# A change to a kernel

A Trainium2 kernel in Tile. Each change is traced through the code before it is run; then its result is given, and at the end why.

## The inputs

From the reference program:

~~~python
D_MODEL = 2048
BATCH = 1
SEQ = 256
DEPTH = 1
GLA_HEADS = 4
GLA_KEY_DIM = D_MODEL // 2
GLA_VAL_DIM = D_MODEL
GLA_HEAD_K = GLA_KEY_DIM // GLA_HEADS
GLA_HEAD_V = GLA_VAL_DIM // GLA_HEADS
GK_RANK = 16
GATE_LOGIT_NORMALIZER = 16.0
GLA_CHUNK = 64
DIFF_HEAD_DIM = 64
DIFF_HEADS = D_MODEL // (2 * DIFF_HEAD_DIM)
DIFF_QK_DIM = DIFF_HEADS * 2 * DIFF_HEAD_DIM
DIFF_VAL_DIM = DIFF_HEADS * 2 * DIFF_HEAD_DIM
Q_BLOCK = 128
SPLIT_SIZES = (
    GLA_KEY_DIM,
    GLA_KEY_DIM,
    GLA_VAL_DIM,
    GLA_VAL_DIM,
    GK_RANK,
    DIFF_QK_DIM,
    DIFF_QK_DIM,
    DIFF_VAL_DIM,
    DIFF_VAL_DIM,
    D_MODEL,
    D_MODEL,
)
N_IN = 4 * GLA_KEY_DIM // 2 + 2 * GLA_VAL_DIM + GK_RANK + 2 * DIFF_QK_DIM + 2 * DIFF_VAL_DIM + 2 * D_MODEL
EPS = 1e-6
kernel_name = "gla_diffattn_gated_hybrid"
_drawn_inputs = setup_inputs
def setup_inputs(seed: int = 0) -> dict:
    key = jax.random.key(seed)
    ks = jax.random.split(key, 13)
    f32 = jnp.float32
    x = jax.random.normal(ks[0], (BATCH, SEQ, D_MODEL), f32)
    pre_norm_g = 1.0 + 0.02 * jax.random.normal(ks[1], (DEPTH, D_MODEL), f32)
    post_norm_g = 1.0 + 0.02 * jax.random.normal(ks[2], (DEPTH, D_MODEL), f32)
    w_in = jax.random.normal(ks[3], (DEPTH, D_MODEL, N_IN), f32) * D_MODEL ** -0.5
    gla_gk_w2 = jax.random.normal(ks[4], (DEPTH, GK_RANK, GLA_KEY_DIM), f32) * GK_RANK ** -0.5
    gla_gk_b = 0.1 * jax.random.normal(ks[5], (DEPTH, GLA_KEY_DIM), f32)
    gla_norm_g = 1.0 + 0.02 * jax.random.normal(ks[6], (DEPTH, GLA_HEAD_V), f32)
    diff_lambda = 0.1 * jax.random.normal(ks[7], (DEPTH, 4, DIFF_HEAD_DIM), f32)
    diff_norm_g = 1.0 + 0.02 * jax.random.normal(ks[8], (DEPTH, 2 * DIFF_HEAD_DIM), f32)
    w_branch_a = jax.random.normal(ks[9], (DEPTH, GLA_VAL_DIM, D_MODEL), f32) * GLA_VAL_DIM ** -0.5
    w_branch_b = jax.random.normal(ks[10], (DEPTH, DIFF_VAL_DIM, D_MODEL), f32) * DIFF_VAL_DIM ** -0.5
    w_out = jax.random.normal(ks[11], (DEPTH, D_MODEL, D_MODEL), f32) * D_MODEL ** -0.5
    return {"x": x, "pre_norm_g": pre_norm_g, "post_norm_g": post_norm_g, "w_in": w_in,
            "gla_gk_w2": gla_gk_w2, "gla_gk_b": gla_gk_b, "gla_norm_g": gla_norm_g,
            "diff_lambda": diff_lambda, "diff_norm_g": diff_norm_g,
            "w_branch_a": w_branch_a, "w_branch_b": w_branch_b, "w_out": w_out}
def setup_inputs(seed=0):
    import zlib
    import numpy as np
    out = dict(_drawn_inputs(seed))
    spreads = {}
    factors = {}
    for name, (base, spread) in spreads.items():
        noise = np.random.default_rng([zlib.crc32(name.encode()), seed]).standard_normal(out[name].shape)
        drawn = base * np.exp(spread * noise) if base else spread * noise
        out[name] = __import__('jax').numpy.asarray(drawn.astype(out[name].dtype))
    for name, factor in factors.items():
        out[name] = (out[name] * factor).astype(out[name].dtype)
    return out
~~~

## The kernel

This version passes the check below.

~~~python
from contextlib import ExitStack
import concourse.bass as bass
from concourse import mybir
from concourse._compat import with_exitstack
F32 = mybir.dt.float32
F32R = mybir.dt.float32r
BF16 = mybir.dt.bfloat16
U8 = mybir.dt.uint8
AF = mybir.ActivationFunctionType
ALU = mybir.AluOpType
AX = mybir.AxisListType
P = 128
D = 2048
S = 256
KT = D // P
EPS = 1e-6
LAM_INIT = 0.2
LEVELS = (1, 2, 4, 8, 16, 32, 64)
VG = (416, 416, 416, 416, 400)
RANK = 16
AHEAD = 4
WARM = 8
def chunk_plan():
    plan = []
    at = 0
    for g, n in enumerate(VG):
        lr = RANK if g == 0 else 0
        plan.append((f"v{g}", "tok", "w_in", ([(6144, RANK)] if lr else []) + [(2048 + at, n - lr if lr else n)]))
        at += n - lr
    for hf in range(2):
        for name, base in (("k", 1024), ("q", 0)):
            for c in range(4):
                plan.append((f"{name}{hf}{c}", "chan", "w_in", [(base + 512 * hf + P * c, P)]))
    for g in range(4):
        plan.append((f"ag{g}", "tok", "w_in", [(4096 + 512 * g, 512)]))
    o = 6144 + RANK
    def heads(g):
        plan.append((f"dv{g}", "tok", "w_in", [(o + 4096 + 512 * g, 512)]))
        plan.append((f"bg{g}", "tok", "w_in", [(o + 6144 + 512 * g, 512)]))
        for pair in range(2):
            for n, name in enumerate(("dq", "dk")):
                for c in (2 * pair, 2 * pair + 1):
                    plan.append((f"{name}{g}{c}", "chan", "w_in", [(o + 2048 * n + 512 * g + P * c, P)]))
    def gate(br, f):
        plan.append((f"m{br}{f}", "chan", "w_in", [(o + 8192 + 2048 * br + P * f, P)]))
    def branch(br, f):
        plan.append((f"y{br}{f}", "chan", ("w_branch_a", "w_branch_b")[br], [(P * f, P)]))
    heads(0)
    heads(1)
    for f in range(KT):
        gate(0, f)
        branch(0, f)
    heads(2)
    heads(3)
    for f in range(KT):
        gate(1, f)
    for f in range(KT):
        branch(1, f)
    for g in range(4):
        plan.append((f"o{g}", "tok", "w_out", [(512 * g, 512)]))
    return plan
@with_exitstack
def hybrid_kernel(ctx: ExitStack, tc, xt, xn, preg, postg, w, w2, gkb, glag, lamv, diffg, ident_d, causal_d, lmask_d, out):
    nc = tc.nc
    pe, act, dve, pool, sp = nc.tensor, nc.scalar, nc.vector, nc.gpsimd, nc.sync
    const = ctx.enter_context(tc.tile_pool(name="const", bufs=1))
    wpool = ctx.enter_context(tc.tile_pool(name="wpool", bufs=3))
    big = ctx.enter_context(tc.tile_pool(name="big", bufs=32))
    small = ctx.enter_context(tc.tile_pool(name="small", bufs=2))
    psum = ctx.enter_context(tc.tile_pool(name="psum", bufs=4, space=bass.MemoryType.PSUM))
    count = [0]
    def u(shape, name, dtype=F32):
        count[0] += 1
        return big.tile(shape, dtype, tag="u", name=f"{name}_{count[0]}")
    def sm(shape, name, dtype=F32, bufs=2):
        count[0] += 1
        return small.tile(shape, dtype, tag=name, name=f"{name}_{count[0]}", bufs=bufs)
    def t2(shape, name):
        count[0] += 1
        return small.tile(shape, F32, tag="t2", name=f"{name}_{count[0]}", bufs=8)
    def ps(tag):
        count[0] += 1
        return psum.tile([P, 512], F32, tag=tag, name=f"{tag}_{count[0]}")
    def f32(ap):
        return ap.bitcast(F32)
    plan = chunk_plan()
    halves = []
    off = 0
    for key, kind, _, cols in plan:
        n = sum(c for _, c in cols)
        size = (4 if kind == "tok" else KT) * n
        for _ in range(KT // 4 if kind == "tok" else 1):
            halves += [(key, off, size, 0), (key, off, size, 1)]
            off += size * P
    ready = {}
    emitted = [0]
    raws = {}
    def emit_half():
        j = emitted[0]
        emitted[0] += 1
        key, at, size, h = halves[j]
        if h == 0:
            raws[at] = wpool.tile([P, 2048], F32, tag="raw", name=f"raw_{at}")
        raw = raws[at]
        src = w[at : at + P * size].rearrange("(p n) -> p n", p=P)
        n = size // 2
        fine = 2 if j == 0 else 1
        if h == 0:
            if j < 8:
                load_x(j)
            for a, b in ((0, n // 2), (n // 2, n), (n, size)) if j == 0 else ((0, n), (n, size)) if j < 8 else ((0, size),):
                sp.dma_start(raw[:, a:b], src[:, a:b])
            if j < 8:
                load_x(j + 1)
        if j < 8:
            prep_x(2 * j)
            if j:
                prep_x(2 * j + 1)
                square_x(j)
        if key == "o3" and j + 1 < len(halves):
            hi_t, lo_t = u([P, 1024], "keep", F32R), u([P, 1024], "keep", F32R)
        else:
            hi_t = wpool.tile([P, 1024], F32R, tag="hi", name=f"hi_{j}")
            lo_t = wpool.tile([P, 1024], F32R, tag="lo", name=f"lo_{j}")
        for i in range(fine):
            a, b = n * i // fine, n * (i + 1) // fine
            r = raw[:, n * h + a : n * h + b]
            act.activation(hi_t[:, a:b], r, AF.Copy)
            dve.tensor_tensor(out=lo_t[:, a:b], in0=r, in1=f32(hi_t[:, a:b]), op=ALU.subtract)
            if j == 0 and i == 0:
                prep_x(1)
                square_x(0)
        ready[j] = (key, hi_t, lo_t)
    used = [0]
    def take(key):
        j = used[0]
        used[0] += 1
        while emitted[0] < min(j + 1 + AHEAD, len(halves)):
            emit_half()
        name, hi, lo = ready.pop(j)
        assert name == key, (name, key)
        return hi, lo
    xh = [u([P, 4, S], "xh", F32R) for _ in range(4)]
    xl = [u([P, 4, S], "xl", F32R) for _ in range(4)]
    preg_s = const.tile([P, KT], F32, name="preg_s")
    pool.dma_start(preg_s, preg)
    act.preload_act_table_set("natural_log_exp_and_others")
    xraw = [u([P, 4, S], "xraw") for _ in range(4)]
    def load_x(i):
        sp.dma_start(xraw[i // 2][:, 2 * (i % 2) : 2 * (i % 2) + 2, :], xt[:, 2 * i : 2 * i + 2, :])
    def prep_x(kt):
        i, j = kt // 4, kt % 4
        src = xraw[i][:, j, :]
        g = preg_s[:, kt : kt + 1]
        hi = xh[i][:, j, :]
        act.activation(hi, src, AF.Copy, scale=g)
        dve.scalar_tensor_tensor(out=xl[i][:, j, :], in0=src, scalar=g, in1=f32(hi), op0=ALU.mult, op1=ALU.subtract)
    ssum = t2([P, 512], "ssum")
    def square_x(i):
        src = xraw[i // 2][:, 2 * (i % 2) : 2 * (i % 2) + 2, :].rearrange("p a t -> p (a t)")
        t = t2([P, 512], "xsq") if i else ssum
        act.activation(t, src, AF.Square)
        if i:
            pool.tensor_tensor(out=ssum, in0=ssum, in1=t, op=ALU.add)
    ident = const.tile([P, P], F32, name="ident")
    causal = const.tile([P, 3, P], F32, name="causal")
    lmask = const.tile([P, len(LEVELS) + 2, S], U8, name="lmask")
    w2_raw = u([P, 1024], "w2_raw")
    w2_s = u([P, 1024], "w2_s", F32R)
    pool.memset(w2_raw, 0.0)
    gkb_s = const.tile([P, 8], F32, name="gkb_s")
    glag_s = const.tile([P, 4], F32, name="glag_s")
    diffg_s = const.tile([P, 1], F32, name="diffg_s")
    lam_s = sm([P, 4, 64], "lam_s", bufs=1)
    def load_constants():
        for i in range(4):
            sp.dma_start(w2_raw[32 * i : 32 * i + RANK, :], w2)
        sp.dma_start(ident, ident_d)
        for t, src in ((gkb_s, gkb), (glag_s, glag), (diffg_s, diffg), (causal, causal_d)):
            sp.dma_start(t, src)
        sp.dma_start(lam_s, lamv.partition_broadcast(P))
        yield
        for n in range(0, len(LEVELS) + 2, 4):
            m = min(4, len(LEVELS) + 2 - n)
            t = u([P, 4, S], "lmask")
            sp.dma_start(t[:, :m, :], lmask_d[:, n : n + m, :])
            pool.tensor_copy(lmask[:, n : n + m, :], t[:, :m, :])
            yield
    ones = const.tile([P, P], F32, name="ones")
    dve.memset(ones, 1.0)
    warm = ps("bg")
    for _ in range(WARM):
        pe.matmul(warm[:, :P], ones, ones, start=True, stop=True)
    rstd = const.tile([P, 2], F32, name="rstd")
    half_rstd = const.tile([P, 2], F32, name="half_rstd")
    rstd_bc = const.tile([P, S], F32, name="rstd_bc")
    neg_lam = const.tile([P, 1], F32, name="neg_lam")
    neg_half = const.tile([P, 8], F32, name="neg_half")
    pool.memset(neg_half, -0.5)
    def rsqrt(dst, src):
        pool.tensor_tensor(out=dst, in0=src, in1=neg_half[:, : src.free_size()], op=ALU.pow)
    def norm():
        bank = ps("bg")
        for b in range(2):
            for i in range(2):
                c = S * i + P * b
                pe.matmul(bank[:, 2 * b : 2 * b + 2], ssum[:, c : c + P], ones[:, :2], start=i == 0, stop=i == 1)
        tot = sm([P, 2], "ssq2", bufs=1)
        dve.tensor_scalar(out=tot, in0=bank[:, :4].rearrange("p (b i) -> p b i", b=2)[:, :, 0], scalar1=1.0 / D, scalar2=EPS, op0=ALU.mult, op1=ALU.add)
        rsqrt(rstd, tot)
        dve.tensor_scalar(out=half_rstd, in0=rstd, scalar1=0.5, scalar2=None, op0=ALU.mult)
    def norm_row():
        bank = ps("bg")
        for b in range(2):
            diag = sm([P, P], "diag")
            dve.tensor_scalar(out=diag, in0=ident, scalar1=rstd[:, b : b + 1], scalar2=None, op0=ALU.mult)
            pe.matmul(bank[:, P * b : P * b + P], ones, diag, start=True, stop=True)
        dve.tensor_copy(rstd_bc, bank[:, :S])
    def lam():
        prod = sm([P, 2, 64], "lamp", bufs=1)
        for i in range(2):
            dve.tensor_tensor(out=prod[:, i, :], in0=lam_s[:, 2 * i, :], in1=lam_s[:, 2 * i + 1, :], op=ALU.mult)
        dots = sm([P, 2], "lamd", bufs=1)
        dve.tensor_reduce(out=dots, in_=prod, op=ALU.add, axis=AX.X)
        act.activation(dots, dots, AF.Exp)
        dve.tensor_scalar(out=neg_lam, in0=dots[:, 1:2], scalar1=dots[:, 0:1], scalar2=-LAM_INIT, op0=ALU.subtract, op1=ALU.add)
        dve.tensor_scalar(out=diffg_s, in0=diffg_s, scalar1=1.0 - LAM_INIT, scalar2=None, op0=ALU.mult)
    def x_ops(kt):
        return xh[kt // 4][:, kt % 4, :], xl[kt // 4][:, kt % 4, :]
    tasks = []
    DONE = object()
    latest = [None]
    def pump(n=1):
        with tc.issue_after(latest[0]):
            for task in tasks[:n]:
                if next(task, DONE) is DONE:
                    tasks.remove(task)
    def product(out, pairs, first, last):
        for n, (lhs, rhs) in enumerate(pairs):
            i = pe.matmul(out, lhs, rhs, start=first and n == 0, stop=last and n == len(pairs) - 1)
        return i.ins
    def token_major(key, n, ops, step=1):
        banks = [ps("mm"), ps("mm")]
        for q in range(8):
            hi, lo = take(key)
            for j in range(2):
                kt = 2 * q + j
                wh, wl = hi[:, n * j : n * j + n], lo[:, n * j : n * j + n]
                ah, al = ops(kt)
                for b in range(2):
                    t = slice(P * b, P * b + P)
                    latest[0] = product(banks[b][:, :n], ((ah[:, t], wh), (ah[:, t], wl), (al[:, t], wh)), kt == 0, kt == KT - 1)
            if q % 2:
                pump(step)
        return banks
    def channel_major(key, ops):
        o = ps("mm")[:, :S]
        for h in range(2):
            hi, lo = take(key)
            for j in range(8):
                kt = 8 * h + j
                wh, wl = hi[:, P * j : P * j + P], lo[:, P * j : P * j + P]
                ah, al = ops(kt)
                latest[0] = product(o, ((wh, ah), (wh, al), (wl, ah)), kt == 0, kt == KT - 1)
        return o
    def gate(bank, b, dst):
        t = t2([P, 512], "tanh")
        act.activation(t, bank, AF.Tanh, scale=half_rstd[:, b : b + 1])
        dve.scalar_tensor_tensor(out=dst, in0=t, scalar=1.0, in1=bank, op0=ALU.add, op1=ALU.mult)
    def split_out(bank, hi, lo, gain):
        act.activation(hi, bank, AF.Copy, scale=gain)
        dve.scalar_tensor_tensor(out=lo, in0=bank, scalar=gain, in1=f32(hi), op0=ALU.mult, op1=ALU.subtract)
    vh = [u([P, 2, 512], "vh", F32R) for _ in range(4)]
    vl = [u([P, 2, 512], "vl", F32R) for _ in range(4)]
    lr = const.tile([P, 2, P], F32, name="lr")
    pool.memset(lr, 0.0)
    gp = [u([P, 2, 4, P], "gp") for _ in range(2)]
    def forget_gate():
        bank = ps("bg")
        for b in range(2):
            pe.transpose(bank[:, P * b : P * b + P], lr[:, b, :], ident)
        top = t2([P, 512], "lrh").bitcast(F32R)
        lrt = sm([P, S], "lrt", F32R, bufs=1)
        act.activation(top[:, :S], bank[:, :S], AF.Copy)
        for i in (0, 64):
            act.activation(lrt[i : i + 32, :], bank[i : i + 32, :S], AF.Copy)
            r = slice(i + 32, i + 64)
            dve.tensor_tensor(out=lrt[r, :], in0=bank[r, :S], in1=f32(top[r, :S]), op=ALU.subtract)
        top = u([P, 1024], "w2h", F32R)
        r = slice(64, P)
        act.activation(w2_s[:64, :], w2_raw[:64, :], AF.Copy)
        act.activation(top[r, :], w2_raw[r, :], AF.Copy)
        dve.tensor_tensor(out=w2_s[r, :], in0=w2_raw[r, :], in1=f32(top[r, :]), op=ALU.subtract)
        yield
        for hf in range(2):
            for c in range(2):
                bank = ps("bg")
                for i in range(2):
                    ct = 4 * hf + 2 * c + i
                    o = bank[:, S * i : S * i + S]
                    pe.matmul(o, w2_s[:, P * ct : P * ct + P], lrt, start=True, stop=True)
                for i in range(2):
                    ct = 4 * hf + 2 * c + i
                    act.activation(gp[hf][:, :, 2 * c + i, :], bank[:, S * i : S * i + S].rearrange("p (b t) -> p b t", b=2), AF.Identity, bias=gkb_s[:, ct : ct + 1])
            yield
        e = [u([P, 1024], "e") for _ in range(2)]
        z = [t.rearrange("p b c t -> p (b c t)") for t in gp]
        for hf in range(2):
            act.activation(e[hf], z[hf], AF.Abs)
            yield
            act.activation(e[hf], e[hf], AF.Exp, scale=-1.0)
            yield
        for hf in range(2):
            act.activation(e[hf], e[hf], AF.Ln, bias=1.0)
        for hf in range(2):
            yield
            dve.scalar_tensor_tensor(out=z[hf], in0=z[hf], scalar=0.0, in1=e[hf], op0=ALU.min, op1=ALU.subtract)
    def evacuate(start, banks, n, lo):
        c0 = start
        while lo < n:
            h, c = c0 // 512, c0 % 512
            m = min(n - lo, 512 - c)
            for b in range(2):
                src, r = banks[b][:, lo : lo + m], rstd[:, b : b + 1]
                hi = vh[h][:, b, c : c + m]
                act.activation(hi, src, AF.Copy, scale=r)
                dve.scalar_tensor_tensor(out=vl[h][:, b, c : c + m], in0=src, scalar=r, in1=f32(hi), op0=ALU.mult, op1=ALU.subtract)
            lo += m
            c0 += m
    start = 0
    for g, n in enumerate(VG):
        if g == 1:
            tasks.append(load_constants())
        banks = token_major(f"v{g}", n, x_ops)
        if g == 0:
            norm()
            for b in range(2):
                for i in range(4):
                    act.activation(lr[:, b, 32 * i : 32 * i + RANK], banks[b][:, :RANK], AF.Copy, scale=rstd[:, b : b + 1])
            evacuate(0, banks, n, RANK)
            start = n - RANK
        else:
            evacuate(start, banks, n, 0)
            start += n
            if g == 2:
                with tc.issue_after(latest[0]):
                    norm_row()
                lam()
                tasks.append(forget_gate())
    att = [None, None]
    def view(t, off, *dims):
        base = t[:, 0:1] if len(t.shape) == 2 else t.rearrange("p a b c -> p (a b c)")[:, 0:1]
        return bass.AP(base.tensor, base.offset + off, [list(base.ap[0])] + [list(d) for d in dims])
    def gla_scores(hf, q, k):
        pre = gp[hf]
        suf = u([P, 2, 4, P], "suf")
        pool.memset(suf, 0.0)
        aall = u([P, 3, 2, P], "att")
        a = aall[:, :2]
        pool.memset(a, 0.0)
        bank = ps("bg")
        for b in range(2):
            for h in range(2):
                o = bank[:, P * (2 * b + h) : P * (2 * b + h) + P]
                for i in range(2):
                    pe.matmul(o, k[:, b, 2 * h + i, :], q[:, b, 2 * h + i, :], start=i == 0, stop=i == 1)
        dve.copy_predicated(a.rearrange("p b h t -> p (b h t)"), lmask[:, 7:9, :].rearrange("p a t -> p (a t)"), bank)
        yield
        for n, m in enumerate(LEVELS):
            segs = 256 // m
            late = ((512 - m, 2), (2 * m, segs), (1, m))
            early = ((512 + m, 2), (2 * m, segs), (1, m))
            xq = t2([P, 512], "xq")
            xk = t2([P, 512], "xk")
            xqv = xq.rearrange("p (b s m) -> p b s m", b=2, m=m)
            xkv = view(xk, 0, (m, 2), (2 * m, segs), (1, m))
            act.activation(xqv, view(pre, m, *late), AF.Exp, scale=1.0 / 16.0)
            dve.tensor_tensor(out=xqv, in0=xqv, in1=view(q, m, *late), op=ALU.mult)
            if m == 1:
                pool.tensor_copy(xkv, view(k, 0, *early))
            else:
                act.activation(xkv, view(suf, 0, *early), AF.Exp, scale=1.0 / 16.0)
                dve.tensor_tensor(out=xkv, in0=xkv, in1=view(k, 0, *early), op=ALU.mult)
            dve.tensor_tensor(out=view(suf, 0, *early), in0=view(suf, 0, *early), in1=view(pre, 2 * m - 1, (513 - 2 * m, 2), (2 * m, segs), (0, m)), op=ALU.add)
            dve.tensor_tensor(out=view(pre, m, *late), in0=view(pre, m, *late), in1=view(pre, m - 1, (513, 2), (2 * m, segs), (0, m)), op=ALU.add)
            yield
            bank = ps("bg")
            for h in range(2):
                o = bank[:, :S].rearrange("p (b h t) -> p b h t", b=2, h=2)[:, :, h, :]
                for i in range(2):
                    c = 2 * h + i
                    pe.matmul(o, xk[:, P * c : P * c + P], xq.rearrange("p (b c t) -> p b c t", b=2, c=4)[:, :, c, :], start=i == 0, stop=i == 1)
            dims = ((256 - m, 2), (2 * m, P // m), (1, m))
            dve.copy_predicated(view(aall, m, *dims), lmask[:, n, :].rearrange("p (b s m) -> p b s m", b=2, m=m), bank[:, :S].rearrange("p (b s m) -> p b s m", b=2, m=m))
            yield
        xq = t2([P, 512], "xq")
        xk = t2([P, 512], "xk")
        flat = "p c t -> p (c t)"
        act.activation(xq, pre[:, 1].rearrange(flat), AF.Exp, scale=1.0 / 16.0)
        dve.tensor_tensor(out=xq, in0=xq, in1=q[:, 1].rearrange(flat), op=ALU.mult)
        act.activation(xk, suf[:, 0].rearrange(flat), AF.Exp, scale=1.0 / 16.0)
        dve.tensor_tensor(out=xk, in0=xk, in1=k[:, 0].rearrange(flat), op=ALU.mult)
        yield
        bank = ps("bg")
        for h in range(2):
            for i in range(2):
                c = slice(P * (2 * h + i), P * (2 * h + i) + P)
                pe.matmul(bank[:, P * h : P * h + P], xk[:, c], xq[:, c], start=i == 0, stop=i == 1)
        act.activation(aall[:, 2].rearrange(flat), bank[:, :S], AF.Copy)
        ah, al = u([P, 3, 2, P], "ath", F32R), u([P, 3, 2, P], "atl", F32R)
        att[hf] = ah, al
        act.activation(ah, aall, AF.Copy)
        dve.tensor_tensor(out=al, in0=aall, in1=f32(ah), op=ALU.subtract)
        yield
    for hf in range(2):
        ts = {}
        for name in ("k", "q"):
            ts[name] = u([P, 2, 4, P], name)
            for c in range(4):
                o = channel_major(f"{name}{hf}{c}", x_ops).rearrange("p (b t) -> p b t", b=2)
                bc = rstd_bc.rearrange("p (b t) -> p b t", b=2)
                if name == "k":
                    dve.tensor_tensor(out=ts[name][:, :, c, :], in0=o, in1=bc, op=ALU.mult)
                else:
                    dve.scalar_tensor_tensor(out=ts[name][:, :, c, :], in0=o, scalar=1.0 / 16.0, in1=bc, op0=ALU.mult, op1=ALU.mult)
                pump(1)
        tasks.append(gla_scores(hf, ts["q"], ts["k"]))
    oah = [u([P, 2, 2, S], "oah", F32R) for _ in range(4)]
    oal = [u([P, 2, 2, S], "oal", F32R) for _ in range(4)]
    def gla_out(hf, gates):
        og = []
        for h in range(2):
            (ah, al), xh_, xl_ = att[hf], vh[2 * hf + h], vl[2 * hf + h]
            banks = [ps("bg"), ps("bg")]
            trio = lambda i, b: ((ah[:, i, h, :], xh_[:, b, :]), (ah[:, i, h, :], xl_[:, b, :]), (al[:, i, h, :], xh_[:, b, :]))
            product(banks[0], trio(0, 0), True, True)
            product(banks[1], trio(2, 0), True, False)
            product(banks[1], trio(1, 1), False, True)
            ssq = sm([P, 2], "gssq")
            junk = sm([P, 512], "junk", BF16, bufs=1)
            for b in range(2):
                act.activation(junk, banks[b], AF.Square, accum_out=ssq[:, b : b + 1])
            dve.tensor_scalar(out=ssq, in0=ssq, scalar1=1.0 / 512.0, scalar2=EPS, op0=ALU.mult, op1=ALU.add)
            rsqrt(ssq, ssq)
            dve.tensor_tensor(out=ssq, in0=ssq, in1=half_rstd, op=ALU.mult)
            o = gates[h]
            for b in range(2):
                dve.scalar_tensor_tensor(out=o[:, b, :], in0=banks[b], scalar=ssq[:, b : b + 1], in1=o[:, b, :], op0=ALU.mult, op1=ALU.mult)
            og.append(o)
            yield
        for j in range(4):
            bank = ps("bg")
            for h in range(2):
                for b in range(2):
                    pe.transpose(bank[:, P * (2 * h + b) : P * (2 * h + b) + P], og[h][:, b, P * j : P * j + P], ident)
            i = 2 * hf + j // 2
            hi = oah[i][:, j % 2].rearrange("p h t -> p (h t)")
            lo = oal[i][:, j % 2].rearrange("p h t -> p (h t)")
            split_out(bank, hi, lo, glag_s[:, j : j + 1])
            if j % 2:
                yield
    gates = []
    for g in range(4):
        banks = token_major(f"ag{g}", 512, x_ops)
        t = u([P, 2, 512], "ua")
        for b in range(2):
            gate(banks[b], b, t[:, b, :])
        gates.append(t)
        if g % 2:
            tasks.append(gla_out(g // 2, gates[g - 1 :]))
    obh, obl = [], []
    def diff_split(tq, tk):
        q2, kh, kl = u([P, 2, 2, S], "q2", F32R), u([P, 2, 2, S], "kh", F32R), u([P, 2, S], "kl", F32R)
        for m in range(2):
            own, other = slice(64 * m, 64 * m + 64), slice(64 - 64 * m, P - 64 * m)
            act.activation(q2[own, m], tq[own], AF.Copy)
            dve.tensor_tensor(out=q2[other, m], in0=tq[own], in1=f32(q2[own, m]), op=ALU.subtract)
            act.activation(kh[own, m], tk[own], AF.Copy)
            act.activation(kh[other, m], tk[own], AF.Copy)
            dve.tensor_tensor(out=kl[own], in0=tk[own], in1=f32(kh[own, m]), op=ALU.subtract)
        return q2, kh, kl
    def diff_pair(g, pair, tq, tk, vv, uu):
        oh, ol = obh[g], obl[g]
        q2, kh, kl = diff_split(tq, tk)
        cm = causal.rearrange("p a t -> p (a t)")
        cuts = ((0, P), (P, 3 * P))
        yield
        yield
        for h in (2 * pair, 2 * pair + 1):
            i2 = h % 2
            prob = [t2([P, 384], f"prob{m}") for m in range(2)]
            mx = sm([P, 4], "mx", bufs=3)
            z = sm([P, 4], "z", bufs=3)
            banks = [ps("bg"), ps("bg")]
            for b in range(2):
                lo, up = cuts[b]
                t, n = slice(P * b, P * b + P), up - lo
                for m in range(2):
                    pe.matmul(banks[m][:, lo:up], q2[:, m, i2, t], kh[:, m, i2, :n], start=True, stop=False)
                for m in range(2):
                    r = slice(64 * m, 64 * m + 64)
                    pe.matmul(banks[m][:, lo:up], q2[r, m, i2, t], kl[r, i2, :n], start=False, stop=True)
            for m in range(2):
                for b in range(2):
                    lo, up = cuts[b]
                    dve.tensor_tensor_reduce(out=prob[m][:, lo:up], in0=banks[m][:, lo:up], in1=cm[:, lo:up], scale=1.0, scalar=-3e38, op0=ALU.add, op1=ALU.max, accum_out=mx[:, 2 * m + b : 2 * m + b + 1])
            dve.tensor_scalar(out=mx, in0=mx, scalar1=-0.125, scalar2=None, op0=ALU.mult)
            for m in range(2):
                for b in range(2):
                    lo, up = cuts[b]
                    i = 2 * m + b
                    act.activation(prob[m][:, lo:up], prob[m][:, lo:up], AF.Exp, scale=0.125, bias=mx[:, i : i + 1], accum_out=z[:, i : i + 1])
            yield
            c = sm([P, 2], "c", bufs=2)
            dve.reciprocal(out=c, in_=z[:, 2:4])
            dve.scalar_tensor_tensor(out=c, in0=z[:, 0:2], scalar=neg_lam, in1=c, op0=ALU.mult, op1=ALU.mult)
            for b in range(2):
                lo, up = cuts[b]
                dve.scalar_tensor_tensor(out=prob[0][:, lo:up], in0=prob[1][:, lo:up], scalar=c[:, b : b + 1], in1=prob[0][:, lo:up], op0=ALU.mult, op1=ALU.add)
            yield
            bank = ps("bg")
            for i in range(3):
                pe.transpose(bank[:, P * i : P * i + P], prob[0][:, P * i : P * i + P], ident)
            wt = t2([P, 384], "wt")
            act.activation(wt, bank[:, :384], AF.Copy)
            yield
            if h % 2 == 0:
                og = t2([P, 2, 2, P], "ogb")
            bank = ps("bg")
            hv = slice(P * h, P * h + P)
            pe.matmul(bank[:, :P], wt[:, :P], vv[:, 0, hv], start=True, stop=True)
            pe.matmul(bank[:, P : 2 * P], wt[:, P : 2 * P], vv[:, 0, hv], start=True, stop=False)
            pe.matmul(bank[:, P : 2 * P], wt[:, 2 * P :], vv[:, 1, hv], start=False, stop=True)
            ssq = sm([P, 2], "dssq", bufs=2)
            junk = sm([P, P], "junkd", BF16, bufs=1)
            for b in range(2):
                act.activation(junk, bank[:, P * b : P * b + P], AF.Square, accum_out=ssq[:, b : b + 1])
            e = sm([P, 2], "de", bufs=2)
            dve.scalar_tensor_tensor(out=e, in0=z[:, 0:2], scalar=EPS, in1=z[:, 0:2], op0=ALU.mult, op1=ALU.mult)
            dve.scalar_tensor_tensor(out=e, in0=ssq, scalar=1.0 / 128.0, in1=e, op0=ALU.mult, op1=ALU.add)
            rsqrt(e, e)
            dve.tensor_tensor(out=e, in0=e, in1=half_rstd, op=ALU.mult)
            for b in range(2):
                dve.scalar_tensor_tensor(out=og[:, h % 2, b, :], in0=bank[:, P * b : P * b + P], scalar=e[:, b : b + 1], in1=uu[:, b, hv], op0=ALU.mult, op1=ALU.mult)
            yield
        bank = ps("bg")
        for i in range(2):
            for b in range(2):
                pe.transpose(bank[:, P * (2 * i + b) : P * (2 * i + b) + P], og[:, i, b, :], ident)
        hi = oh[:, 2 * pair : 2 * pair + 2, :].rearrange("p h t -> p (h t)")
        lo = ol[:, 2 * pair : 2 * pair + 2, :].rearrange("p h t -> p (h t)")
        split_out(bank, hi, lo, diffg_s)
        yield
    def diff_heads(g):
        banks = token_major(f"dv{g}", 512, x_ops)
        vv = u([P, 2, 512], "dv")
        for b in range(2):
            act.activation(vv[:, b, :], banks[b], AF.Copy, scale=rstd[:, b : b + 1])
        banks = token_major(f"bg{g}", 512, x_ops)
        uu = u([P, 2, 512], "ub")
        for b in range(2):
            gate(banks[b], b, uu[:, b, :])
        obh.append(u([P, 4, S], "obh", F32R))
        obl.append(u([P, 4, S], "obl", F32R))
        for pair in range(2):
            ts = []
            for name in ("dq", "dk"):
                t = t2([P, 2, S], name)
                for c in range(2):
                    o = channel_major(f"{name}{g}{2 * pair + c}", x_ops)
                    dve.tensor_tensor(out=t[:, c, :], in0=o, in1=rstd_bc, op=ALU.mult)
                    pump(1)
                ts.append(t)
            tasks.append(diff_pair(g, pair, ts[0], ts[1], vv, uu))
    def a_ops(kt):
        h, j = kt // 4, kt % 4
        i = 2 * (h // 2) + j // 2
        return oah[i][:, j % 2, h % 2, :], oal[i][:, j % 2, h % 2, :]
    def b_ops(kt):
        return obh[kt // 4][:, kt % 4, :], obl[kt // 4][:, kt % 4, :]
    def merge_gate(br, f, dst):
        o = channel_major(f"m{br}{f}", x_ops)
        dve.tensor_tensor(out=dst, in0=o, in1=rstd_bc, op=ALU.mult)
        act.activation(dst, dst, AF.Tanh, scale=0.5)
    diff_heads(0)
    diff_heads(1)
    part = [u([P, 4, S], "part") for _ in range(4)]
    for f in range(KT):
        t = sm([P, S], "mgate", bufs=3)
        merge_gate(0, f, t)
        pump(1)
        o = channel_major(f"y0{f}", a_ops)
        dve.scalar_tensor_tensor(out=part[f // 4][:, f % 4, :], in0=t, scalar=1.0, in1=o, op0=ALU.add, op1=ALU.mult)
        pump(1)
    diff_heads(2)
    diff_heads(3)
    gb = [u([P, 4, S], "gateb") for _ in range(4)]
    for f in range(KT):
        merge_gate(1, f, gb[f // 4][:, f % 4, :])
        pump(2)
    while tasks:
        pump()
    mh = [u([P, 4, S], "mh", F32R) for _ in range(4)]
    ml = [u([P, 4, S], "ml", F32R) for _ in range(4)]
    for f in range(KT):
        o = channel_major(f"y1{f}", b_ops)
        i, j = f // 4, f % 4
        t = gb[i][:, j, :]
        dve.scalar_tensor_tensor(out=t, in0=t, scalar=1.0, in1=o, op0=ALU.add, op1=ALU.mult)
        dve.tensor_tensor(out=t, in0=t, in1=part[i][:, j, :], op=ALU.add)
        hi = mh[i][:, j, :]
        act.activation(hi, t, AF.Copy, scale=0.5)
        dve.scalar_tensor_tensor(out=ml[i][:, j, :], in0=t, scalar=0.5, in1=f32(hi), op0=ALU.mult, op1=ALU.subtract)
    pg = [u([P, 1024], "pg") for _ in range(2)]
    for i in range(2):
        sp.dma_start(pg[i], postg[1024 * i : 1024 * i + 1024].partition_broadcast(P))
    xres = []
    for b in range(2):
        xres.append([])
        for i in range(2):
            t = u([P, 1024], "xres")
            sp.dma_start(t, xn[P * b : P * b + P, 1024 * i : 1024 * i + 1024])
            xres[b].append(t)
    yg = [[u([P, 1024], "yg") for _ in range(2)] for _ in range(2)]
    ssq = sm([P, 2, 5], "ossq", bufs=1)
    def m_ops(kt):
        return mh[kt // 4][:, kt % 4, :], ml[kt // 4][:, kt % 4, :]
    def square(b, bank, n, i):
        junk = sm([P, 512], "junk", BF16, bufs=1)
        act.activation(junk[:, :n], bank, AF.Square, accum_out=ssq[:, b, i : i + 1])
    def gain(b, bank, lo, n):
        c = slice(lo % 1024, lo % 1024 + n)
        dve.tensor_tensor(out=yg[b][lo // 1024][:, c], in0=bank, in1=pg[lo // 1024][:, c], op=ALU.mult)
    def subtotal(b, parts):
        r = sm([P, 1], "or", bufs=2)
        dve.tensor_reduce(out=r, in_=ssq[:, b, :parts], op=ALU.add, axis=AX.X)
        dve.tensor_scalar(out=r, in0=r, scalar1=1.0 / D, scalar2=EPS, op0=ALU.mult, op1=ALU.add)
        return r
    def last_part(b, bank, lo, n, i, r):
        square(b, bank, n, i)
        dve.scalar_tensor_tensor(out=r, in0=ssq[:, b, i : i + 1], scalar=1.0 / D, in1=r, op0=ALU.mult, op1=ALU.add)
        rsqrt(r, r)
        gain(b, bank, lo, n)
        for lo, up, mixed, queue in ((0, 512, False, sp), (512, 1024, False, act), (1024, 1536, False, sp), (1536, 2048, False, act)):
            c = slice(lo % 1024, lo % 1024 + up - lo)
            t, x = yg[b][lo // 1024][:, c], xres[b][lo // 1024][:, c]
            if mixed:
                act.activation(t, t, AF.Copy, scale=r)
                pool.tensor_tensor(out=t, in0=t, in1=x, op=ALU.add)
            else:
                dve.scalar_tensor_tensor(out=t, in0=t, scalar=r, in1=x, op0=ALU.mult, op1=ALU.add)
            queue.dma_start(out[P * b : P * b + P, lo:up], t)
    for g in range(3):
        banks = token_major(f"o{g}", 512, m_ops)
        for b in range(2):
            square(b, banks[b], 512, g)
            gain(b, banks[b], 512 * g, 512)
    bank = ps("mm")
    kept = []
    for q in range(8):
        kept.append(take("o3"))
        for j in range(2):
            wh, wl = (t[:, 512 * j : 512 * j + 512] for t in kept[q])
            ah, al = (t[:, :P] for t in m_ops(2 * q + j))
            product(bank, ((ah, wh), (ah, wl), (al, wh)), q + j == 0, q == 7 and j == 1)
    last_part(0, bank, 1536, 512, 3, subtotal(0, 3))
    for c in range(2):
        bank = ps("mm")
        for kt in range(KT):
            lo = 512 * (kt % 2) + 256 * c
            wh, wl = (t[:, lo : lo + 256] for t in kept[kt // 2])
            ah, al = (t[:, P:] for t in m_ops(kt))
            product(bank[:, :256], ((ah, wh), (ah, wl), (al, wh)), kt == 0, kt == KT - 1)
        if c == 0:
            square(1, bank[:, :256], 256, 3)
            gain(1, bank[:, :256], 1536, 256)
            r = subtotal(1, 4)
        else:
            last_part(1, bank[:, :256], 1792, 256, 4, r)
def kernel(**inputs):
    import numpy as np
    import concourse.bacc as bacc
    import concourse.tile as tile
    from concourse.bass_utils import run_bass_kernel_spmd
    a = {n: np.asarray(x) for n, x in inputs.items()}
    f = np.float32
    flip = lambda t: np.concatenate([t[:P], t[P:][::-1]], axis=0)
    x = flip(a["x"][0])
    mats = {n: a[n][0] for n in ("w_in", "w_branch_a", "w_branch_b", "w_out")}
    pieces = []
    for _, kind, src, cols in chunk_plan():
        m = np.concatenate([mats[src][:, c : c + n] for c, n in cols], axis=1) if len(cols) > 1 else mats[src][:, cols[0][0] : cols[0][0] + cols[0][1]]
        n = m.shape[1]
        t = m.reshape(KT, P, n).transpose(1, 0, 2)
        for q in range(4) if kind == "tok" else (None,):
            s = t if q is None else t[:, 4 * q : 4 * q + 4]
            pieces.append(np.ascontiguousarray(s).reshape(-1))
    w = np.concatenate(pieces)
    i = np.arange(P)
    low = i[None, :] <= i[:, None]
    causal = np.stack([np.where(low, 0.0, -1e30), np.zeros((P, P)), np.where(low.T, 0.0, -1e30)], axis=1).astype(f)
    lmask = np.zeros((P, len(LEVELS) + 2, S), f)
    for n, m in enumerate(LEVELS):
        for b in range(2):
            for c, t in enumerate(t for t in range(P) if (t // m) % 2 == 1 - b):
                ok = i // m == t // m + (1 if b else -1)
                for h in range(2):
                    lmask[:, n, 128 * b + 64 * h + c] = ok
    eye = np.eye(P, dtype=f)
    for r in range(2):
        lmask[:, len(LEVELS) + r] = np.concatenate([eye, eye], axis=1)
    arrays = {
        "xt": np.ascontiguousarray(x.T.reshape(KT, P, S).transpose(1, 0, 2)),
        "xn": np.ascontiguousarray(x),
        "preg": np.ascontiguousarray(a["pre_norm_g"][0].reshape(KT, P).T),
        "postg": np.ascontiguousarray(a["post_norm_g"][0]),
        "w": w,
        "w2": np.ascontiguousarray(a["gla_gk_w2"][0]),
        "gkb": np.ascontiguousarray(a["gla_gk_b"][0].reshape(8, P).T),
        "glag": np.ascontiguousarray(a["gla_norm_g"][0].reshape(4, P).T),
        "lamv": np.ascontiguousarray(a["diff_lambda"][0]),
        "diffg": np.ascontiguousarray(a["diff_norm_g"][0].reshape(P, 1)),
        "ident": np.eye(P, dtype=f),
        "causal": causal,
        "lmask": lmask,
    }
    nc = bacc.Bacc("TRN2", target_bir_lowering=False, num_devices=1)
    args = [nc.dram_tensor(f"in_{n}_dram", v.shape, mybir.dt.from_np(v.dtype), kind="ExternalInput").ap() for n, v in arrays.items()]
    args.append(nc.dram_tensor("out_0_dram", (S, D), F32, kind="ExternalOutput").ap())
    with tile.TileContext(nc) as tc:
        hybrid_kernel(tc, *args)
    r = run_bass_kernel_spmd(nc, [{f"in_{n}_dram": v for n, v in arrays.items()}], core_ids=[0])
    return flip(r.results[0]["out_0_dram"]).reshape(1, S, D)
~~~

## The check

Each version is built for the chip and then run in the instruction-level simulator with its race detector on. The run must end, and the outputs must be finite and agree with the reference within bounds. A version can fail by a data race, a semaphore race, a deadlock, NaN or inf, wrong values, a read of memory that it has not written, or a refusal by the build. The simulator fills memory that was never written with NaN and refuses most reads of bytes that still belong to an earlier tile. Tile gives a tile its slot at its first write; tiles of one tag take their slots in the order in which the code first writes them, while other ready work may be reordered; a deadlock over slots is found when the kernel is built. The race detector takes semaphore waits and drains, with what follows from them, as order. Queue order serves between TensorE's matmuls and transposes, except in the row-tile case below; on another engine it does not order a compute instruction's write after an earlier compute instruction's read, whatever the distance. It also counts as data races, when nothing orders them, two engines on one PSUM bank and 32-partition quadrant, reads included; two matmuls from different row tiles of one tiling mode into one bank and quadrant; and two Pool instructions in which different Q7 cores both read or both write the same 16 partitions, the cores being counted from each operand's start partition. A wait on an engine's compute instruction covers its earlier compute instructions. Most reads of SBUF or PSUM bytes last written under another tensor's name are refused, padding included.

## Change 1, to the kernel above

~~~diff
--- before.py
+++ after.py
@@ -272,9 +272,11 @@
         dve.scalar_tensor_tensor(out=lo, in0=bank, scalar=gain, in1=f32(hi), op0=ALU.mult, op1=ALU.subtract)
     vh = [u([P, 2, 512], "vh", F32R) for _ in range(4)]
     vl = [u([P, 2, 512], "vl", F32R) for _ in range(4)]
-    lr = const.tile([P, 2, P], F32, name="lr")
+    lr = u([P, 2, P], "lr")
     pool.memset(lr, 0.0)
     gp = [u([P, 2, 4, P], "gp") for _ in range(2)]
+    ones_r = const.tile([P, P], F32R, name="ones_r")
+    act.activation(ones_r, ones, AF.Copy)
     def forget_gate():
         bank = ps("bg")
         for b in range(2):
@@ -358,26 +360,32 @@
         aall = u([P, 3, 2, P], "att")
         a = aall[:, :2]
         pool.memset(a, 0.0)
-        bank = ps("bg")
-        for b in range(2):
-            for h in range(2):
-                o = bank[:, P * (2 * b + h) : P * (2 * b + h) + P]
-                for i in range(2):
-                    pe.matmul(o, k[:, b, 2 * h + i, :], q[:, b, 2 * h + i, :], start=i == 0, stop=i == 1)
-        dve.copy_predicated(a.rearrange("p b h t -> p (b h t)"), lmask[:, 7:9, :].rearrange("p a t -> p (a t)"), bank)
+        e2, es = u([P, 2, 4, P], "e2"), u([P, 768], "es")
+        pairs = "p (g i t) -> p g i t"
+        def add_pairs(dst, src, n):
+            dst = dst.rearrange("p (g t) -> p g t", t=n)
+            src = src.rearrange(pairs, i=2, t=n)
+            pool.tensor_tensor(out=dst, in0=src[:, :, 0, :], in1=src[:, :, 1, :], op=ALU.add)
+        pool.tensor_tensor(out=e2, in0=q, in1=k, op=ALU.mult)
+        add_pairs(es[:, :512], e2.rearrange("p b c t -> p (b c t)"), P)
         yield
         for n, m in enumerate(LEVELS):
             segs = 256 // m
             late = ((512 - m, 2), (2 * m, segs), (1, m))
             early = ((512 + m, 2), (2 * m, segs), (1, m))
             xq = t2([P, 512], "xq")
-            xk = t2([P, 512], "xk")
             xqv = xq.rearrange("p (b s m) -> p b s m", b=2, m=m)
-            xkv = view(xk, 0, (m, 2), (2 * m, segs), (1, m))
+            if m > 1:
+                xk = t2([P, 512], "xk")
+                xkv = view(xk, 0, (m, 2), (2 * m, segs), (1, m))
             act.activation(xqv, view(pre, m, *late), AF.Exp, scale=1.0 / 16.0)
             dve.tensor_tensor(out=xqv, in0=xqv, in1=view(q, m, *late), op=ALU.mult)
             if m == 1:
-                pool.tensor_copy(xkv, view(k, 0, *early))
+                pool.tensor_tensor(out=xqv, in0=xqv, in1=view(k, 0, *early), op=ALU.mult)
+                add_pairs(es[:, 512:], xq, 64)
+                eh, el = u([P, 768], "eh", F32R), u([P, 768], "el", F32R)
+                act.activation(eh, es, AF.Copy)
+                dve.tensor_tensor(out=el, in0=es, in1=f32(eh), op=ALU.subtract)
             else:
                 act.activation(xkv, view(suf, 0, *early), AF.Exp, scale=1.0 / 16.0)
                 dve.tensor_tensor(out=xkv, in0=xkv, in1=view(k, 0, *early), op=ALU.mult)
@@ -385,11 +393,19 @@
             dve.tensor_tensor(out=view(pre, m, *late), in0=view(pre, m, *late), in1=view(pre, m - 1, (513, 2), (2 * m, segs), (0, m)), op=ALU.add)
             yield
             bank = ps("bg")
-            for h in range(2):
-                o = bank[:, :S].rearrange("p (b h t) -> p b h t", b=2, h=2)[:, :, h, :]
-                for i in range(2):
-                    c = 2 * h + i
-                    pe.matmul(o, xk[:, P * c : P * c + P], xq.rearrange("p (b c t) -> p b c t", b=2, c=4)[:, :, c, :], start=i == 0, stop=i == 1)
+            if m == 1:
+                yield
+                full = ps("bg")
+                for o, c in ((full, slice(0, 512)), (bank[:, :S], slice(512, 768))):
+                    pe.matmul(o, ones_r, eh[:, c], start=True, stop=False)
+                    pe.matmul(o, ones_r, el[:, c], start=False, stop=True)
+                dve.copy_predicated(a.rearrange("p b h t -> p (b h t)"), lmask[:, 7:9, :].rearrange("p a t -> p (a t)"), full)
+            else:
+                for h in range(2):
+                    o = bank[:, :S].rearrange("p (b h t) -> p b h t", b=2, h=2)[:, :, h, :]
+                    for i in range(2):
+                        c = 2 * h + i
+                        pe.matmul(o, xk[:, P * c : P * c + P], xq.rearrange("p (b c t) -> p b c t", b=2, c=4)[:, :, c, :], start=i == 0, stop=i == 1)
             dims = ((256 - m, 2), (2 * m, P // m), (1, m))
             dve.copy_predicated(view(aall, m, *dims), lmask[:, n, :].rearrange("p (b s m) -> p b s m", b=2, m=m), bank[:, :S].rearrange("p (b s m) -> p b s m", b=2, m=m))
             yield
~~~

### Trace

1. The diff in order.
 - Hunk 1: `lr` moves from `const` to tag `u` (32 slots). `ones_r` [128,128] F32R is added to `const`, written by ScalarE from `ones`.
 - Hunk 2: the diagonal scores in `gla_scores` become Pool products `e2`, `es` (tag `u`), with a helper `add_pairs`. At `m == 1`, `xk` (tag `t2`) is no longer drawn, and `es[:, 512:]`, `eh`, `el` are written.
 - Hunk 3: at `m == 1` there is one extra `yield`, then four matmuls with `ones_r` into two "bg" banks. `copy_predicated` into `a` moves here.

2. `lr` and `ones_r`. Who writes `lr` before its transposes? `pool.memset(lr, 0.0)` writes all of it, and ScalarE then overwrites columns 32i to 32i+15. Its last read is in `forget_gate`. `ones` comes from `dve.memset` before `act.activation(ones_r, ones, AF.Copy)`. Both are initialised.

3. Shapes of the new products. `e2` flattens to 1024 = 4 groups × 2 × 128 and gives `es[:, :512]`, where group g = 2b+h matches the order of `a`. `add_pairs(es[:, 512:], xq, 64)` takes 512 = 4 × 2 × 64 and gives 256 columns, total 768. Every column of `es` is written before `act.activation(eh, es, AF.Copy)`. The Pool operands are all in SBUF and start at partition 0, so each core stays on its own 16 partitions.

4. Matmuls of the new branch. `full` receives 512 fp32, one whole bank, and `bank[:, :S]` another. Each has `start=True` then `start=False`, so each accumulation opens and closes alone in its bank. The all-ones stationary operand puts the column sum on every partition, and `lmask` selects the positions. With `eh` plus `el` the sum keeps its precision. No wrong value is seen here.

5. Slots of `u`. A busy point is `ag3`, with step 2 of the second `gla_scores`: xh, xl, vh, vl 16; gp, k, q 3; ath, atl 2; suf, att 2; es, eh, el 3; ua 3. That is 29 of 32. At the later `ath`, `atl` of half 1, `es`, `eh`, `el` are gone, and the count comes to about 31. This does not overflow.

6. The extra `yield` shifts the schedule of tasks, so the pumps are counted. `pump(1)` advances only `tasks[0]`. Before, `gla_scores` had 1 + 14 + 2 = 17 yields, so 18 calls with the finishing one. Now it has 18 yields and 19 calls. `gla_out` has 4 yields and 5 calls. `diff_pair` has 2 + 2·4 + 1 = 11 yields and 12 calls.
 Pumps from the start of the second k/q half up to the first `dq` of `diff_heads(1)`: 8 (k1, q1) + 16 (ag0 to ag3) + 4 + 4 + 8 (`diff_heads(0)`) + 4 + 4 (dv1, bg1) = 48. The task list never runs empty in this span.
 Before: 18+18+5+5 = 46, so 2 calls of the first `diff_pair` (g 0, pair 0) fell inside bg1. Now: 19+19+5+5 = 48, so none do.

7. Does that shift matter for a rotating tag? `t2` has `bufs=8`, and `tq`, `tk` of each pending pair live there until that pair's `diff_split`. Calls of `diff_pair`: 1 split; 2 empty; 3 scores and exp of the first head (prob0, prob1); 4 combine; 5 transposes and `wt`; 6 `og`; 7 scores of the second head; 8 combine; 9 `wt`; 10 output; 11 `split_out`.
 Passing version in `diff_heads(1)`: pair 0 pumps calls 3 to 6, pair 1 pumps calls 7 to 10. At call 7 the live `t2` tiles are dq, dk of (0,1), dq, dk of (1,0), dq of (1,1), `ogb`, prob0, prob1: exactly 8. dk of (1,1) comes after call 8, when prob1 is dead: again 8. `wt` at call 9 follows the last read of prob0: 8. It fits with nothing to spare.

8. Changed version. Pair 0 of `diff_heads(1)` pumps calls 1 to 4:
 - dq10 written, then call 1 frees dq00, dk00.
 - Call 3 draws prob0, prob1. Call 4 kills prob1.
 Pair 1 pumps calls 5 to 8:
 - dq11 written, then call 5 draws `wt`: dq01, dk01, dq10, dk10, dq11, prob0, `wt` = 7.
 - Call 6 draws `ogb`; prob0 is dead: 7.
 - dk11 is written by `dve.tensor_tensor(out=t[:, c, :], in0=o, in1=rstd_bc, op=ALU.mult)` with c = 0, then `pump(1)` runs call 7.
 - Call 7: `prob = [t2([P, 384], f"prob{m}") for m in range(2)]`. Live: dq01, dk01, dq10, dk10, dq11, dk11, `ogb` = 7; prob0 makes 8; prob1 is a ninth.

9. Can one of the eight be released without prob1?
 - prob0 is read last by the transposes of call 9, after the combine `in0=prob[1][:, lo:up]`, so it needs prob1.
 - `ogb` is read last by the transposes of call 11, which need the second head's output, so prob1.
 - dq01, dk01 are released by `diff_split` of (0,1). Could that be reordered ahead, as ready work? It writes `q2`, `kh`, `kl` of tag `u`, while call 11 of (0,0) makes the first writes of `obh[0]`, `obl[0]`, also tag `u`, earlier in code order. Tiles of one tag are first written in code order, so `q2` of (0,1) must follow `obh[0]`, which needs call 11, which needs prob1.
 - dq10, dk10, dq11, dk11 are read by still later splits, behind the same chain.
 Every holder waits on prob1 and prob1 waits on a holder. This is a cycle over slots of `t2`.

10. Could the ordering of first writes let prob1 in ahead of dk11? dk11's c = 0 write stands before call 7 in the code, so dk11 takes its slot first. Dropping `xk` at `m == 1` does not help, since those tiles are dead long before.

11. Weighing. The new arithmetic, operands and initialisation in steps 2 to 5 hold. The added `yield`, met once in each of the two score tasks, delays the first `diff_pair` by two calls and raises the `t2` need from 8 to 9 against 8 slots. The cycle does not depend on timing, and the build looks for it before any run. The forecast is a deadlock over slots found when the kernel is built.

Verdict before the run: it deadlocks (chance of passing: 5 in 100).

### Result

The version deadlocked.

~~~text
DeadlockException: Deadlock detected!
Tile prob1_263_4524 (needed by I-4539, InstCustomDveAnt from kernel.py::522) is waiting for a slot of tag 't2' of pool 'small' (bufs=8); all of that tag's slots are held by dk_197_3491, dk_240_4170, dk_260_4462, dq_191_3360, dq_234_4036, dq_250_4319, ogb_255_4446, prob0_262_4523.
Tile mm_335_5678 (needed by I-5685, InstMatmult from kernel.py::240) is waiting for a slot of tag 'mm' of pool 'psum' (bufs=4); all of that tag's slots are held by mm_307_5240, mm_321_5401, mm_327_5534, mm_333_5610.
Tile mgate_332_5609 (needed by I-5669, InstTensorTensor from kernel.py::599) is waiting for a slot of tag 'mgate' of pool 'small' (bufs=3); all of that tag's slots are held by mgate_303_5172, mgate_313_5316, mgate_323_5466.
Tile hi_201_5641 (needed by I-5643, InstActivation from kernel.py::128) is waiting for a slot of tag 'hi' of pool 'wpool' (bufs=3); all of that tag's slots are held by hi_198_5537, hi_199_5565, hi_200_5613.
Tile raw_25985024_5814 (needed by I-5815, InstDMACopy from kernel.py::112) is waiting for a slot of tag 'raw' of pool 'wpool' (bufs=3); all of that tag's slots are held by raw_25198592_5611, raw_25460736_5679, raw_25722880_5740.
If the tiles on a line above must be live at the same time, raise bufs= for their tag or give some of them another tag.
  line 746, in kernel: with tile.TileContext(nc) as tc:
~~~

## Trying a fix

Steps 6, 8 and 9 found this fault: prob1_263 is the ninth t2 tile against bufs=8, and the eight named dk, dq, ogb and prob0 tiles hold the slots. The added yield before full = ps("bg") is the faulty line; removing it restores 18 calls per gla_scores task.

~~~diff
--- before.py
+++ after.py
@@ -395,5 +395,4 @@
             bank = ps("bg")
             if m == 1:
-                yield
                 full = ps("bg")
                 for o, c in ((full, slice(0, 512)), (bank[:, :S], slice(512, 768))):
~~~

Both score tasks again finish in 18 calls, so every diff_pair call falls where it did in the passing kernel, where t2 peaks at exactly 8. The column-sum arithmetic stays. es, eh and el still fit among 32 u slots, and two bg banks of 4 serve the diagonal and level 1. A value or race fault hidden behind the build refusal remains the main risk; no tile pool grows. Chance of passing: 88 in 100.

The patched version passed the check.

The run confirms that without the added `yield` the build finds no deadlock and the new column sums pass; the patched version was not run on a chip. The patch cures the fault and adds no order. It gives up the extra pump between the products and their matmuls at `m == 1`. Eight of eight `t2` slots, counted in step 7, leave nothing to spare, so another `yield` in an earlier task needs the same recount.

## Why change 1 failed

A new tile waits for a slot of its tag, and slots go in the code order of first writes: a rule of the check, as the notes on it state. When every holder is released only after work that needs the new tile, the build stops. Before the change, the first `diff_pair` took its first two calls inside bg1, and that lead kept the need of `t2` at 8.

On a chip. The build stops while the instructions are being ordered, so no program exists and nothing reaches a chip.

The trace in hindsight. Steps 6, 8 and 9 hold on what decided the result. In step 8 the 7 at call 5 and the 7 at call 6 each count one tile too many: prob0 is read for the last time before `wt` is written, and `wt` before `ogb` is, so 6 are live; the nine at call 7 stand. Step 8 decided it, with step 6's pump count behind it: 48 pumps against 48 calls. Step 5's total of 29 is right. Its "about 31" is too high: `gp`, `k`, `q` and `suf` of half 1 are read for the last time before its `ath` is written, so a count in code order gives 27. The message shows no wait on tag `u`. The failing version never starts, so its run says nothing of steps 2 to 4; the patched version keeps the lines that they argue about and passes, which agrees with them. No deciding line was left out.

To carry over. When a change adds or removes a `yield` in a task advanced by counted pumps, or changes the pumps, recount which call of each later task falls between which tile writes, and compare the live tiles of each rotating tag with `bufs` there.
